# Rescheduling of a hand-synchronised two-layer decoder kernel: sum-of-squares split between Pool and PE, reordered DVE and ACT work, and earlier routing and mixing set-up

A Trainium2 kernel in raw Bass, reviewed for correctness before it was run.

## The reference

~~~python
import jax, jax.numpy as jnp
from jax import lax
import numpy as np
D_MODEL = 1024
BATCH = 1
SEQ = 256
DEPTH = 2
DEC_BATCH = 8
DEC_SEQ = 4
PAST_LEN = 2048
PAGE_SIZE = 128
CHUNK = 128
N_GROUPS_A = 8
D_A = 1024
GROUP_A = D_A // N_GROUPS_A
D_B = 1024
CONV_W = 3
D_PLE = 256
N_KEYS = 128
N_EXPERTS = N_KEYS * N_KEYS
PEER_HEADS = 8
D_QUERY = 256
D_HALF = D_QUERY // 2
TOPK = 16
PEER_BLOCK = 256
EPS = 1e-6
D_IN = 2 * D_A + 3 * D_B + 2 * D_MODEL
kernel_name = 'hybrid_gmlp_shortconv_peer_decoder_step'
def _rmsnorm(x, g):
    xf = x.astype(jnp.float32)
    y = xf * lax.rsqrt(jnp.mean(xf * xf, axis=-1, keepdims=True) + EPS)
    return (y * g.astype(jnp.float32)).astype(x.dtype)
def _chunk_gmlp(u, v, w_s, b_s):
    bsz, L, _ = v.shape
    n_chunks = -(-L // CHUNK)
    pad = n_chunks * CHUNK - L
    vp = jnp.pad(v, ((0, 0), (0, pad), (0, 0)))
    vc = vp.reshape(bsz, n_chunks, CHUNK, N_GROUPS_A, GROUP_A)
    mask = jnp.tril(jnp.ones((CHUNK, CHUNK), dtype=bool))
    w = jnp.where(mask[None], w_s, jnp.zeros_like(w_s))
    s = jnp.einsum('gts,bcsgd->bctgd', w, vc) + b_s.T[None, None, :, :, None]
    s = s.reshape(bsz, n_chunks * CHUNK, D_A)[:, :L]
    return u * s
def _short_conv(xc, prev, conv_w):
    L = xc.shape[1]
    xp = jnp.concatenate([prev.astype(xc.dtype), xc], axis=1)
    y = conv_w[0] * xp[:, :L] + conv_w[1] * xp[:, 1:L + 1] + conv_w[2] * xp[:, 2:]
    return y, xp[:, L:]
def _peer(h, w_q, k1, k2, u_tab, v_tab):
    bsz, L, d = h.shape
    T = bsz * L
    nb = -(-T // PEER_BLOCK)
    hf = jnp.pad(h.reshape(T, d), ((0, nb * PEER_BLOCK - T), (0, 0)))
    hb = hf.reshape(nb, PEER_BLOCK, d)
    def block_fn(xb):
        q = (xb @ w_q).reshape(PEER_BLOCK, PEER_HEADS, D_QUERY)
        s1 = jnp.einsum('thd,kd->thk', q[..., :D_HALF], k1).astype(jnp.float32)
        s2 = jnp.einsum('thd,kd->thk', q[..., D_HALF:], k2).astype(jnp.float32)
        t1, i1 = lax.top_k(s1, TOPK)
        t2, i2 = lax.top_k(s2, TOPK)
        cand = (t1[..., :, None] + t2[..., None, :]).reshape(PEER_BLOCK, PEER_HEADS, TOPK * TOPK)
        ts, ic = lax.top_k(cand, TOPK)
        e1 = jnp.take_along_axis(i1, ic // TOPK, axis=-1)
        e2 = jnp.take_along_axis(i2, ic % TOPK, axis=-1)
        eid = e1 * N_KEYS + e2
        g = jax.nn.softmax(ts, axis=-1)
        ue = u_tab[eid]
        a = jax.nn.gelu(jnp.einsum('thkd,td->thk', ue, xb).astype(jnp.float32))
        ve = v_tab[eid]
        return jnp.einsum('thk,thkd->td', (g * a).astype(xb.dtype), ve)
    out = lax.map(block_fn, hb).reshape(nb * PEER_BLOCK, d)[:T]
    return out.reshape(bsz, L, d)
def _layer(x, pe, conv_prev, ln1, w_in, ln_v, w_s, b_s, conv_w, w_a, w_b, w_o,
           ln2, w_q, k1, k2, u_tab, v_tab, ln3, w_pg, w_ple):
    h = _rmsnorm(x, ln1)
    z = h @ w_in
    idx = [D_A, 2 * D_A, 2 * D_A + D_B, 2 * D_A + 2 * D_B, 2 * D_A + 3 * D_B,
           2 * D_A + 3 * D_B + D_MODEL]
    u, v, bg, cg, xin, ga, gb = jnp.split(z, idx, axis=-1)
    u = jax.nn.gelu(u)
    v = _rmsnorm(jax.nn.gelu(v), ln_v)
    ya = _chunk_gmlp(u, v, w_s, b_s) @ w_a
    yc, conv_new = _short_conv(cg * xin, conv_prev, conv_w)
    yb = (bg * yc) @ w_b
    x = x + (jax.nn.sigmoid(ga) * ya + jax.nn.sigmoid(gb) * yb) @ w_o
    x = x + _peer(_rmsnorm(x, ln2), w_q, k1, k2, u_tab, v_tab)
    x = x + jax.nn.sigmoid(_rmsnorm(x, ln3) @ w_pg) * (pe @ w_ple)
    return x, v, conv_new
def setup_inputs(seed: int = 0) -> dict:
    key = jax.random.key(seed)
    ks = jax.random.split(key, 32)
    f32 = jnp.float32
    nrm = lambda k, s, sc: (jax.random.normal(k, s, f32) * sc).astype(f32)
    gain = lambda k, s: 1.0 + 0.02 * jax.random.normal(k, s, f32)
    return {
        'x_prompt': nrm(ks[0], (BATCH, SEQ, D_MODEL), 1.0),
        'x_sample': nrm(ks[1], (DEC_BATCH, DEC_SEQ, D_MODEL), 1.0),
        'state_conv': nrm(ks[2], (DEPTH, DEC_BATCH, CONV_W - 1, D_B), 1.0),
        'p_prompt': nrm(ks[3], (DEPTH, BATCH, SEQ, D_PLE), 1.0),
        'p_sample': nrm(ks[4], (DEPTH, DEC_BATCH, DEC_SEQ, D_PLE), 1.0),
        'ln1': gain(ks[5], (DEPTH, D_MODEL)),
        'w_in': nrm(ks[6], (DEPTH, D_MODEL, D_IN), D_MODEL ** -0.5),
        'ln_v': gain(ks[7], (DEPTH, D_A)),
        'w_s': nrm(ks[8], (DEPTH, N_GROUPS_A, CHUNK, CHUNK), CHUNK ** -0.5),
        'b_s': gain(ks[9], (DEPTH, N_GROUPS_A, CHUNK)),
        'conv_w': nrm(ks[10], (DEPTH, CONV_W, D_B), CONV_W ** -0.5),
        'w_a': nrm(ks[11], (DEPTH, D_A, D_MODEL), D_A ** -0.5),
        'w_b': nrm(ks[12], (DEPTH, D_B, D_MODEL), D_B ** -0.5),
        'w_o': nrm(ks[13], (DEPTH, D_MODEL, D_MODEL), D_MODEL ** -0.5),
        'ln2': gain(ks[14], (DEPTH, D_MODEL)),
        'w_q': nrm(ks[15], (DEPTH, D_MODEL, PEER_HEADS * D_QUERY), D_MODEL ** -0.5),
        'k1': nrm(ks[16], (DEPTH, N_KEYS, D_HALF), D_HALF ** -0.5),
        'k2': nrm(ks[17], (DEPTH, N_KEYS, D_HALF), D_HALF ** -0.5),
        'u_tab': nrm(ks[18], (DEPTH, N_EXPERTS, D_MODEL), D_MODEL ** -0.5),
        'v_tab': nrm(ks[19], (DEPTH, N_EXPERTS, D_MODEL), PEER_HEADS ** -0.5),
        'ln3': gain(ks[20], (DEPTH, D_MODEL)),
        'w_pg': nrm(ks[21], (DEPTH, D_MODEL, D_MODEL), D_MODEL ** -0.5),
        'w_ple': nrm(ks[22], (DEPTH, D_PLE, D_MODEL), D_PLE ** -0.5),
        'ln_f': gain(ks[23], (D_MODEL,)),
    }
def reference(x_prompt, x_sample, state_conv, p_prompt, p_sample, ln1, w_in, ln_v,
              w_s, b_s, conv_w, w_a, w_b, w_o, ln2, w_q, k1, k2, u_tab, v_tab,
              ln3, w_pg, w_ple, ln_f):
    conv_p0 = jnp.zeros((x_prompt.shape[0], CONV_W - 1, D_B), x_prompt.dtype)
    xp, xs = x_prompt, x_sample
    conv_prompt, conv_sample, v_sample = [], [], []
    for i in range(DEPTH):
        lp = (ln1[i], w_in[i], ln_v[i], w_s[i], b_s[i], conv_w[i], w_a[i], w_b[i], w_o[i],
              ln2[i], w_q[i], k1[i], k2[i], u_tab[i], v_tab[i], ln3[i], w_pg[i], w_ple[i])
        xp, _, cp = _layer(xp, p_prompt[i], conv_p0, *lp)
        xs, vs, cs = _layer(xs, p_sample[i], state_conv[i], *lp)
        conv_prompt.append(cp)
        conv_sample.append(cs)
        v_sample.append(vs)
    y_prompt = _rmsnorm(xp, ln_f)
    y_sample = _rmsnorm(xs, ln_f)
    return (y_prompt, y_sample, jnp.stack(conv_prompt), jnp.stack(conv_sample), jnp.stack(v_sample))
_drawn_inputs = setup_inputs
def setup_inputs(seed=0):
    import zlib
    import numpy as np
    out = dict(_drawn_inputs(seed))
    spreads = {}
    factors = {'ln3': 19.532, 'ln_f': 8.435}
    for name, (base, spread) in spreads.items():
        noise = np.random.default_rng([zlib.crc32(name.encode()), seed]).standard_normal(out[name].shape)
        drawn = base * np.exp(spread * noise) if base else spread * noise
        out[name] = __import__('jax').numpy.asarray(drawn.astype(out[name].dtype))
    for name, factor in factors.items():
        out[name] = (out[name] * factor).astype(out[name].dtype)
    return out
~~~

## The kernel before

This version passed the check below.

Parts that the change does not touch are left out, as marked.

~~~python
import concourse.bass as bass
from concourse import mybir
from contextlib import ExitStack
P = 128
DEPTH = 2
D = 1024
C = D // P
SEQ, DEC_B, DEC_S = 256, 8, 4
DEC = DEC_B * DEC_S
T = SEQ + DEC
CHUNK = 128
GROUPS = 8
HEADS = 8
KEYS = 128
TOPK = 16
D_PLE = 256
CP = D_PLE // P
EPS = 1e-6
TILES = SEQ // P
PER_BLOCK = P // DEC
S_BLOCKS = HEADS // PER_BLOCK
BLOCKS = S_BLOCKS + TILES * HEADS
PAIRS = BLOCKS // 2
PICKS = S_BLOCKS * TOPK
RING = 3
N_EXPERTS = KEYS * KEYS
W_SCALE = 32768.0
W_TINY = 2.0 ** -24
EXT = 2 + SEQ + DEC_B * (2 + DEC_S)
SEGS = ["v", "u", "c", "x", "b", "ga", "gb"]
Q_A = 14
Q_B = 16
Q_O = 18
Q_Q = 20
Q_U = 24
Q_V = Q_U + KEYS // 4
Q_PLE = Q_V + KEYS // 4
Q_PG = Q_PLE + 1
QUADS = Q_PG + 2
UNITS = 4 * QUADS
U_MIX = 16
GROUP = 4
N_GROUPS = SEQ // GROUP
PER_QUAD = N_GROUPS // U_MIX
U_ONLY = 3
U_TOP = KEYS // 4 - U_ONLY - U_MIX
N_FINE = 4 * (U_TOP + U_ONLY)
LOWS = KEYS + 1
E_MIX = 4 * (U_TOP + U_ONLY)
EVACS = UNITS - KEYS
NORMS = 4
SQUARES = 4 * C
OUT_BANK = [4, 5, 6, 7, 2, 3, 4, 5]
PLE_BANK = [0, 0, 6, 2]
PREPS = 8 * C + CP
T_OPS = 4 * C
HALF = KEYS // 8
X_UNITS = C * T // SEQ
X_UPS = 2 * C
# ... lines 60 to 63 left out
ALU = mybir.AluOpType
ACT = mybir.ActivationFunctionType
AX = mybir.AxisListType
LOWEST = -3.0e38
def hybrid_trunk(nc, stream, u_rows, x_in, pe_in, conv_in, gains_in, ws_in, ws_blk_in, bias_in, keys_in,
                 y_out, conv_out, v_out):
    ctx = ExitStack()
    with ctx:
        def sb(name, shape, dt, where=ctx):
            return where.enter_context(nc.sbuf_tensor(name, shape, dt))
        def sem(name):
            return ctx.enter_context(nc.semaphore(name))
# ... lines 76 to 147 left out
        ps = ctx.enter_context(nc.psum_tensor("ps", [P, 8, 512], F32))
# ... lines 149 to 158 left out
        x_keep = nc.dram_tensor("x_keep", (P, C * T), F32, kind="Internal").ap()
# ... lines 160 to 233 left out
        block = ctx.enter_context(nc.Block())
        def flat(ap):
            return ap.rearrange("p a b -> p (a b)")
        def sample(ap):
# ... lines 238 to 258 left out
        def _(pool):
            v_rows = stream.rearrange("k p n -> (k p) n")
            pool.iota(iota[:, :], [[1, P]], base=0, channel_multiplier=0,
                      allow_small_or_imprecise_dtypes=True).then_inc(const_pool, 1)
            pool.wait_ge(const_dve, 3)
            pool.affine_select(ident[:, :], ident[:, :], [[-1, P]], ALU.is_equal, 0.0, base=0,
                               channel_multiplier=1).then_inc(const_pool, 1)
            def sum_chunks(n, order=range(C)):
                acc = sq[:, order[0], :]
                for k in range(1, C):
                    pool.wait_ge(sq_ok, n + k + 1)
                    a = pool.tensor_tensor(acc, acc, sq[:, order[k], :], ALU.add)
                    if k < C - 1:
                        pool.drain()
                a.then_inc(sum_ok, 1)
            with pool.Fori(0, DEPTH) as L:
                sum_chunks(L * SQUARES)
                pool.wait_ge(x_up, L * X_UPS + C)
                pool.sem_inc(passed, 1)
                pool.memset(ws_blk[:, :, :], 0.0)
                pool.drain()
                pool.dma_start(ws[:, :, :], ws_in[bass.ds(L, 1)].rearrange("o p g t -> (o p) g t")
# ... lines 281 to 319 left out
                pool.dma_start(conv_out[bass.ds(L, 1)].rearrange("o p c s -> (o p) (c s)"),
                               flat(after[:, :, :])).then_inc(out_c, 16)
                pool.wait_ge(t_ok, L * T_OPS + 3 * C)
                pool.sem_inc(passed, 1)
                pool.dma_start(keys[:, :, :], keys_in[bass.ds(L, 1)].rearrange("o p h k -> (o p) h k")
                               ).then_inc(keys_got, 16)
                sum_chunks(L * SQUARES + 2 * C)
                pool.wait_ge(evac, L * EVACS + (4 + 4 * Q_Q))
                pool.sem_inc(passed, 1)
                pool.dma_start(x_keep, flat(x[:, :, :])).then_inc(kept, 16)
                pool.wait_ge(lo, L * UNITS + 4 * Q_U + 2)
                pool.sem_inc(passed, 1)
                pool.sem_inc(lo_half, 2)
# ... lines 333 to 335 left out
                with pool.Fori(0, U_TOP + U_ONLY) as i:
                    for j in range(4):
                        pool.wait_ge(hi_half, L * N_FINE + i * 4 + (j + 1))
                        lower((j + 2) % 4, 0, D // 2).then_inc(lo_half, 1)
                        pool.wait_ge(hi, L * UNITS + i * 4 + (4 * Q_U + j + 3))
                        lower((j + 2) % 4, D // 2, D).then_inc(lo, 1)
                def gather(k):
# ... lines 343 to 366 left out
                for k in range(RING - 1, 2 * PICKS):
                    gather(k)
                    if k == PICKS:
                        pool.wait_ge(m_lo, L * KEYS + X_UNITS)
                        pool.sem_inc(passed, 1)
                        pool.dma_start(flat(x[:, :, :]), x_keep).then_inc(back, 16)
                pool.drain()
                sum_chunks(L * SQUARES + 3 * C)
# ... lines 375 to 384 left out
        def _(act):
            for _ in range(4):
                act.nop().then_inc(evac, 1)
            act.wait_ge(const_dve, 3)
            def squares(c):
                act.activation(sq[:, c, :], x[:, c, :], ACT.Square).then_inc(sq_ok, 1)
            act.wait_ge(gains_got, 16)
            for c in range(C):
# ... lines 393 to 399 left out
            with act.Fori(0, DEPTH) as L:
# ... lines 401 to 405 left out
                def split_ple(j):
                    act.wait_ge(raw_in[j], (q0 + Q_PLE) * 16 + 16)
                    act.activation(w_hi[:, j % 2, 0:D // 2], raw[:, j, 0:D // 2], ACT.Copy).then_inc(hi, 1)
                def segment(q_first, quads, evacuate):
                    with act.Fori(0, quads) as i:
                        for j in range(4):
                            act.wait_ge(mm, u0 + i * 4 + (4 * q_first + j + 1))
                            evacuate(i, j).then_inc(evac, 1)
                            split(i + (q_first + (j + 2) // 4), (j + 2) % 4)
                def fine_segment(first, quads, beside=None):
                    with act.Fori(first, first + quads) as i:
                        for j in range(4):
                            k = (j + 2) % 4
                            act.wait_ge(mm_half, L * N_FINE + i * 4 + (j + 1))
                            act.wait_ge(raw_in[k], (q0 + i) * 16 + (16 * (Q_U + (j + 2) // 4) + 16))
                            act.activation(w_hi[:, k % 2, 0:D // 2], raw[:, k, 0:D // 2], ACT.Copy
                                           ).then_inc(hi_half, 1)
                            act.wait_ge(mm, u0 + i * 4 + (4 * Q_U + j + 1))
                            act.activation(w_hi[:, k % 2, D // 2:D], raw[:, k, D // 2:D], ACT.Copy
                                           ).then_inc(hi, 1)
                            act.activation(unit_ap(mat, i * 4 + j), ps[:, j, 0:SEQ], ACT.Gelu_apprx_tanh
                                           ).then_inc(evac, 1)
                            if beside is not None:
                                beside(i * 4 + j)
                def bring_table(func):
                    act.activation(spare[:, :], eps[:, :], func)
                def mean_root(n):
                    bring_table(ACT.Sqrt)
                    act.wait_ge(ss_ok, L * NORMS + n)
                    act.activation(root[:, :], ps[:, 4, 0:T], ACT.Sqrt, bias=eps[:, 0:1],
                                   scale=1.0 / D).then_inc(rt_ok, 1)
                def upper(dst, src, scale=1.0):
                    act.activation(dst, src, ACT.Copy, scale=scale).then_inc(op_hi, 1)
# ... lines 439 to 442 left out
                def to_z(first, func):
                    def evacuate(i, j):
                        return act.activation(unit_ap(z, i * 4 + (first + j)), ps[:, j, 0:T], func)
                    return evacuate
                def step(q, j):
                    act.wait_ge(mm, u0 + q * 4 + (j + 1))
                    split(q + (j + 2) // 4, (j + 2) % 4)
                def gelu(n):
                    emptied(n)
                    return act.activation(unit_ap(z, n), unit_ap(z, n), ACT.Gelu_apprx_tanh)
                step(0, 0)
                step(0, 1)
                mean_root(1)
                gelu(0)
                gelu(1)
                for j in (2, 3):
                    step(0, j)
                    gelu(j)
                for j in range(4):
                    step(1, j)
                    gelu(4 + j)
                act.drain()
                with act.Fori(0, 2) as i:
                    for j in range(4):
                        step(i + 2, j)
                        gelu(i * 4 + (8 + j))
                        act.wait_ge(t_ok, L * T_OPS + i * 4 + (j + 1))
                        upper(unit_ap(b_hi, i * 4 + j), unit_ap(t_op, i * 4 + j))
                        act.activation(unit_ap(sq, i * 4 + j), unit_ap(z, i * 4 + j), ACT.Square).then_inc(sq_ok, 1)
                step(4, 0)
                step(4, 1)
                mean_root(2)
                for j in range(4):
                    if j >= 2:
                        step(4, j)
                    act.activation(z[:, 16 + j, :], ps[:, j, 0:T], ACT.Copy).then_inc(evac, 1)
                segment(5, 1, to_z(20, ACT.Copy))
# ... lines 480 to 542 left out
                for j in range(4):
                    step(Q_Q + 3, j)
                act.wait_ge(out_c, L * 16 + 16)
                act.wait_ge(xs_ok, L + 1)
# ... lines 547 to 551 left out
                                   ps[:, 6 + g % 2, :], ACT.Copy).then_inc(sc_in, 1)
                act.drain()
                act.activation(iota_ps, iota[:, :], ACT.Copy).then_inc(iota_ok, 1)
                act.wait_ge(kept, L * 16 + 16)
                bring_table(ACT.Gelu_apprx_tanh)
                def one_tiles(e, n):
                    return act.activation(mat[:, bass.ds(e, n), :].rearrange("p o t -> p (o t)"),
                                          ones[:, 0:1].to_broadcast([P, n * SEQ]), ACT.Copy)
                fine_segment(0, 1)
                fine_segment(1, U_TOP - 1, lambda u: one_tiles(u + (KEYS - 4 * U_TOP), 1))
                act.wait_ge(top_ok, L + 1)
                act.activation(route[:, 2, :, :], route[:, 2, :, :], ACT.Exp).then_inc(ex_ok, 1)
                bring_table(ACT.Gelu_apprx_tanh)
                fine_segment(U_TOP, U_ONLY - 1)
                act.wait_ge(rT_in, L + 1)
                act.sem_inc(passed, 1)
                below = (KEYS - 4 * (U_TOP - 1) - E_MIX) // 4
                fine_segment(U_TOP + U_ONLY - 1, 1,
                             lambda u: one_tiles((u - (E_MIX - 4)) * below + E_MIX, below))
                act.drain().then_inc(ones_ok, 1)
                def low_halves(g, b, of):
                    act.wait_ge(hot_up, L * N_GROUPS + g + 1)
                    for t in of:
                        act.activation(hots[b][:, 2, t, :], hots[b][:, 0, t, :], ACT.Copy,
                                       scale=routeT[:, 3, bass.ds(g * GROUP + t, 1)]).then_inc(hot_low, 1)
                def mixing_gelu(j):
                    act.activation(ps[:, j, 0:SEQ], ps[:, j, 0:SEQ], ACT.Gelu_apprx_tanh).then_inc(au_ok, 1)
                def mat_upper(e, j):
                    act.activation(h_hi[:, j, 0:SEQ], unit_ap(mat, e), ACT.Copy).then_inc(m_hi, 1)
                low_halves(0, 0, range(GROUP))
                with act.Fori(0, U_MIX - 1) as i:
                    for j in range(4):
                        low_halves(i * PER_QUAD + (j + 1), (j + 1) % 2, range(GROUP // 2))
                        step(i + (Q_U + U_TOP + U_ONLY), j)
                        low_halves(i * PER_QUAD + (j + 1), (j + 1) % 2, range(GROUP // 2, GROUP))
                        mixing_gelu(j)
                for j in range(3):
                    low_halves((U_MIX - 1) * PER_QUAD + (j + 1), (j + 1) % 2, range(GROUP // 2))
                    step(Q_V - 1, j)
                    low_halves((U_MIX - 1) * PER_QUAD + (j + 1), (j + 1) % 2, range(GROUP // 2, GROUP))
                    mixing_gelu(j)
                act.wait_ge(g_used, L * N_GROUPS + (N_GROUPS + 2))
                act.sem_inc(passed, 1)
                act.activation(m_first[:, 0, :], mat[:, 0, :], ACT.Copy).then_inc(m_hi, 1)
                act.wait_ge(mm, u0 + 4 * Q_V)
# ... lines 597 to 600 left out
                act.wait_ge(evac, L * EVACS + (4 + 4 * Q_V))
                act.sem_inc(passed, 1)
                def expert_quads(first, last):
                    with act.Fori(first, last) as i:
# ... lines 605 to 686 left out
            act.activation(spare[:, :], eps[:, :], ACT.Sqrt)
            act.wait_ge(ss_ok, DEPTH * NORMS + 1)
            act.activation(root[:, :], ps[:, 4, 0:T], ACT.Sqrt, bias=eps[:, 0:1], scale=1.0 / D).then_inc(rt_ok, 1)
        @block.vector
        def _(dve):
            dve.memset(ones[:, :], 1.0).then_inc(const_dve, 1)
            dve.memset(ident[:, :], 1.0).then_inc(const_dve, 1)
            dve.memset(eps[:, :], EPS).then_inc(const_dve, 1)
# ... lines 695 to 716 left out
            with dve.Fori(0, DEPTH) as L:
                u0 = dve.snap(L * UNITS)
                def split(q, j):
                    dve.wait_ge(hi, u0 + q * 4 + (j + 1))
                    dve.tensor_tensor(w_lo[:, j % 2, :], raw[:, j, :], w_hi[:, j % 2, :].bitcast(F32),
                                      ALU.subtract).then_inc(lo, 1)
                def ahead(q, j):
                    split(q + (j + 2) // 4, (j + 2) % 4)
                def segment(q_first, quads):
# ... lines 726 to 729 left out
                def gain(kind, c):
                    return gains[:, :, :, :].rearrange("p l k c -> p (l k c)")[:, bass.ds(L * (8 * C) + kind * C + c, 1)]
                def evacuated(quads):
                    dve.wait_ge(evac, L * EVACS + (4 + 4 * quads))
                def inverse_root(n):
                    dve.wait_ge(rt_ok, L * NORMS + n)
                    dve.reciprocal(root[:, :], root[:, :])
                    dve.drain()
                def normalised(kind, c, src):
                    dve.scalar_tensor_tensor(out=unit_ap(t_op, c), in0=unit_ap(src, c), scalar=gain(kind, c),
                                             in1=root[:, :], op0=ALU.mult, op1=ALU.mult).then_inc(t_ok, 1)
                def lower(n, c, hi_of, lo_of, src):
                    dve.wait_ge(op_hi, L * PREPS + n + 1)
                    dve.tensor_tensor(unit_ap(lo_of, c), unit_ap(src, c), unit_ap(hi_of, c).bitcast(F32),
                                      ALU.subtract).then_inc(op_lo, 1)
                def lower_scaled(n, c, kind, hi_of, lo_of):
                    dve.wait_ge(op_hi, L * PREPS + n + 1)
                    dve.scalar_tensor_tensor(out=lo_of[:, c, :], in0=x[:, c, :], scalar=gain(kind, c),
                                             in1=hi_of[:, c, :].bitcast(F32), op0=ALU.mult, op1=ALU.subtract
                                             ).then_inc(op_lo, 1)
                def evacuate(q, j, dst, factor):
                    dve.wait_ge(mm, u0 + q * 4 + (j + 1))
                    dve.tensor_tensor(dst, ps[:, j, 0:T], factor, ALU.mult).then_inc(evac, 1)
                ahead(0, 0)
                ahead(0, 1)
                inverse_root(1)
                evacuate(0, 0, z[:, 0, :], root[:, :])
                evacuate(0, 1, z[:, 1, :], root[:, :])
                for n in range(2, 8):
                    evacuate(n // 4, n % 4, z[:, n, :], root[:, :])
                    ahead(n // 4, n % 4)
                with dve.Fori(0, 2) as i:
                    for j in range(4):
                        evacuate(i + 2, j, unit_ap(z, i * 4 + (8 + j)), root[:, :])
                        normalised(0, i * 4 + j, x)
                        ahead(i + 2, j)
                        lower(i * 4 + (C + j), i * 4 + j, b_hi, b_lo, t_op)
                ahead(4, 0)
                ahead(4, 1)
                inverse_root(2)
                for n in range(2, 8):
                    ahead(4 + n // 4, n % 4)
                    if n < 6:
                        for c in (2 * n - 4, 2 * n - 3):
# ... lines 774 to 808 left out
                for u in range(8):
                    ahead(12 + u // 4, u % 4)
                    if u == 0:
                        tap(1, 7)
# ... lines 813 to 815 left out
                conv_gate(7)
                evacuated(Q_A)
                dve.sem_inc(passed, 1)
                with dve.Fori(0, 2) as i:
                    for j in range(4):
                        evacuate(i + Q_A, j, unit_ap(z, i * 4 + (40 + j)), unit_ap(z, i * 4 + (40 + j)))
                        ahead(i + Q_A, j)
                        dve.wait_ge(op_hi, L * PREPS + i * 4 + (3 * C + j + 1))
                        dve.tensor_tensor(unit_ap(b_lo, i * 4 + j), unit_ap(z, i * 4 + (32 + j)),
                                          unit_ap(b_hi, i * 4 + j).bitcast(F32), ALU.subtract).then_inc(op_lo, 1)
                dve.wait_ge(out_v, L * 16 + 16)
                dve.sem_inc(passed, 1)
                with dve.Fori(0, 2) as i:
                    for j in range(4):
                        evacuate(i + Q_B, j, unit_ap(t_op, i * 4 + j), unit_ap(z, i * 4 + (48 + j)))
                        ahead(i + Q_B, j)
                        dve.wait_ge(evac, L * EVACS + i * 4 + (4 * Q_B + j + 5))
                        dve.tensor_tensor(unit_ap(t_op, i * 4 + j), unit_ap(t_op, i * 4 + j),
                                          unit_ap(z, i * 4 + (40 + j)), ALU.add).then_inc(t_ok, 1)
                        lower(i * 4 + (4 * C + j), i * 4 + j, h_hi, h_lo, t_op)
                for c in range(C):
                    dve.wait_ge(mm, u0 + (4 * Q_O + c + 1))
                    dve.tensor_tensor(x[:, c, :], x[:, c, :], ps[:, c % 4, 0:T], ALU.add).then_inc(evac, 1)
                    ahead(Q_O + c // 4, c % 4)
                    lower_scaled(5 * C + c, c, 2, b_hi, b_lo)
                ahead(Q_Q, 0)
                ahead(Q_Q, 1)
                inverse_root(3)
                evacuate(Q_Q, 0, z[:, 0, :], root[:, :])
                evacuate(Q_Q, 1, z[:, 1, :], root[:, :])
                for j in (2, 3):
                    evacuate(Q_Q, j, z[:, j, :], root[:, :])
                    ahead(Q_Q, j)
                with dve.Fori(0, 2) as i:
                    for j in range(4):
                        evacuate(i + (Q_Q + 1), j, unit_ap(z, i * 4 + (4 + j)), root[:, :])
                        normalised(2, i * 4 + j, x)
                        ahead(i + (Q_Q + 1), j)
                        lower(i * 4 + (6 * C + j), i * 4 + j, h_hi, h_lo, t_op)
                for j in range(4):
                    evacuate(Q_Q + 3, j, z[:, 12 + j, :], root[:, :])
                    ahead(Q_Q + 3, j)
                def top16(pairs):
                    for dst, idx, src, spare in pairs:
# ... lines 860 to 917 left out
                of_all = [P, BLOCKS, TOPK]
                dve.tensor_copy(inverse, route[:, 2, :, 0])
                dve.drain()
                dve.tensor_tensor(route[:, 2, :, :], route[:, 2, :, :], inverse.unsqueeze(2).to_broadcast(of_all),
                                  ALU.subtract)
                dve.drain().then_inc(top_ok, 1)
                dve.wait_ge(ex_ok, L + 1)
                dve.tensor_reduce(total[:, :], route[:, 2, :, :], AX.X, ALU.add)
                dve.drain()
                dve.reciprocal(inverse, total[:, :])
                dve.drain()
                dve.tensor_tensor(route[:, 2, :, :], route[:, 2, :, :], inverse.unsqueeze(2).to_broadcast(of_all),
                                  ALU.mult)
                dve.drain().then_inc(rt_w, 1)
                dve.tensor_copy(share[:, :], flat(route[:, 2, 0:S_BLOCKS, :]))
                dve.wait_ge(rT_ok, L + 1)
                for k in range(2):
                    dve.tensor_copy(routeT[:, k, :], ps[:, 4 + k, 0:SEQ])
                dve.tensor_scalar(w_up[:, :], ps[:, 6, 0:SEQ], W_SCALE, None, ALU.mult)
                dve.drain()
                dve.tensor_copy(routeT[:, 2, :], w_up[:, :])
                dve.drain()
                dve.scalar_tensor_tensor(out=routeT[:, 3, :], in0=ps[:, 6, 0:SEQ], scalar=W_SCALE, in1=routeT[:, 2, :],
                                         op0=ALU.mult, op1=ALU.subtract)
# ... lines 942 to 946 left out
                dve.tensor_copy(share_ps, w_up[:, :])
                dve.drain().then_inc(rT_in, 1)
                def matches(g, b):
                    grid = [P, 2, GROUP, P]
                    dve.tensor_tensor(hots[b][:, 0:2, :, :], iota_ps.unsqueeze(1).unsqueeze(1).to_broadcast(grid),
                                      routeT[:, 0:2, bass.ds(g * GROUP, GROUP)].unsqueeze(3).to_broadcast(grid),
                                      ALU.is_equal).then_inc(hot_eq, 1)
                def shared(g, b):
                    dve.wait_ge(hot_eq, L * N_GROUPS + g + 1)
                    dve.tensor_tensor(hots[b][:, 0, :, :], hots[b][:, 0, :, :],
                                      share_ps[:, bass.ds(g * GROUP, GROUP)].unsqueeze(2).to_broadcast([P, GROUP, P]),
                                      ALU.mult).then_inc(hot_up, 1)
                def spread(i, last=False):
                    for k in range(PER_QUAD):
                        g = i * PER_QUAD + k
                        dve.wait_ge(g_ok, L * N_GROUPS + g + 1)
                        dve.wait_ge(evac, L * EVACS + i * 4 + (4 * (Q_U + U_TOP + U_ONLY) + 4 + k))
                        part = mat[:, :, bass.ds(g * GROUP, GROUP)]
                        dve.tensor_tensor(part, part, ps[:, 4 + k % 2, :].rearrange("p (k e) -> p e k", k=GROUP),
                                          ALU.mult).then_inc(g_used, 1)
                        if not (last and k >= PER_QUAD - 2):
                            matches(g + 2, k % 2)
                            shared(g + 2, k % 2)
                        if not (last and k == PER_QUAD - 1):
                            dve.wait_ge(au_ok, L * (4 * U_MIX) + i * 4 + (k + 1))
                            dve.wait_ge(g_used, L * N_GROUPS + g + 3)
                            tile = unit_ap(mat, i * 4 + (E_MIX + k))
                            dve.tensor_tensor(tile, tile, ps[:, k, 0:SEQ], ALU.mult).then_inc(evac, 1)
                dve.wait_ge(iota_ok, L + 1)
                dve.sem_inc(passed, 1)
                dve.wait_ge(ones_ok, L + 1)
                dve.sem_inc(passed, 1)
                evacuated(Q_U + U_TOP + U_ONLY)
                matches(0, 0)
                matches(1, 1)
                shared(0, 0)
                shared(1, 1)
                with dve.Fori(0, U_MIX - 1) as i:
                    spread(i)
                spread(U_MIX - 1, last=True)
                def last_tile():
                    dve.wait_ge(au_ok, (L + 1) * (4 * U_MIX))
                    dve.wait_ge(g_used, (L + 1) * N_GROUPS + 2)
                    tile = mat[:, KEYS - 1, :]
                    dve.tensor_tensor(tile, tile, ps[:, 3, 0:SEQ], ALU.mult).then_inc(evac, 1)
                def mat_lower(e, j):
                    dve.wait_ge(m_hi, L * KEYS + e + 1)
# ... lines 994 to 1012 left out
                def first_half(u):
                    lower_half(u, 0, lambda: dve.wait_ge(v_hi, L * (KEYS - 2) + (u + 1)), v_lo)
                def second_half(u):
                    lower_half(u, 1, lambda: dve.wait_ge(hi, u0 + (4 * Q_V + u + 3)), lo)
                def landed(k):
                    before = (2 * PICKS - k % RING + RING - 1) // RING
# ... lines 1019 to 1024 left out
                def weighted(k):
                    landed(k)
                    w = act_s[:, k - PICKS:k - PICKS + 1]
                    if k == PICKS:
                        dve.tensor_scalar(acc[:, :], ring[k % RING], w, None, ALU.mult).then_inc(ring_used, 1)
                    else:
                        dve.wait_ge(ring_used, L * (2 * PICKS) + k)
# ... lines 1032 to 1119 left out
                next_lower(C - 1)
            dve.wait_ge(rt_ok, DEPTH * NORMS + 1)
            dve.reciprocal(root[:, :], root[:, :])
            dve.drain()
            for c in range(C):
                dve.scalar_tensor_tensor(out=t_op[:, c, :], in0=x[:, c, :], scalar=gains[:, DEPTH - 1, 7, c:c + 1],
                                         in1=root[:, :], op0=ALU.mult, op1=ALU.mult).then_inc(t_ok, 1)
        @block.tensor
        def _(pe):
            pe.wait_ge(const_dve, 3)
            pe.wait_ge(const_pool, 2)
            def sum_squares(n, acc=0):
                pe.wait_ge(sum_ok, n)
                pe.matmul(ps[:, 4, 0:T], ones[:, :], sq[:, acc, :], start=True, stop=True).then_inc(ss_ok, 1)
            with pe.Fori(0, DEPTH) as L:
                u0 = pe.snap(L * UNITS)
                e0 = pe.snap(L * EVACS)
                def product(out, j, col, rhs_hi, rhs_lo, first, last):
                    wh = w_hi[:, j % 2, col:col + P]
                    wl = w_lo[:, j % 2, col:col + P]
                    pe.matmul(out, wh, rhs_hi, start=first, stop=False)
                    pe.matmul(out, wh, rhs_lo, start=False, stop=False)
                    return pe.matmul(out, wl, rhs_hi, start=False, stop=last)
                def unit(q, j, evac_q, a_hi, a_lo):
                    pe.wait_ge(lo, u0 + q * 4 + (j + 1))
# ... lines 1145 to 1148 left out
                def segment(q_first, quads, a_hi=h_hi, a_lo=h_lo, skipped=0):
                    pe.sem_inc(passed, 1)
                    with pe.Fori(0, quads) as i:
                        for j in range(4):
# ... lines 1153 to 1155 left out
                def first_quad(q, n, skipped=0, a_hi=h_hi, a_lo=h_lo, squares=None,
                               order=range(C), until=(0, 0, 0, 0)):
                    for j in range(4):
                        if until[j]:
                            pe.wait_ge(evac, e0 + ((q - skipped) * 4 + until[j]))
                        pe.wait_ge(lo, u0 + (q * 4 + j + 1))
                        pe.wait_ge(evac, e0 + ((q - skipped) * 4 + j + 1))
                        for k, c in enumerate(order):
                            if j == 0:
                                operand(n + k + 1)
                            m = product(ps[:, j, 0:T], j, c * P, a_hi[:, c, :], a_lo[:, c, :], k == 0, k == C - 1)
                        m.then_inc(mm, 1)
                        if j == 1 and squares is not None:
                            sum_squares(L * NORMS + squares, order[0])
                first_quad(0, 0, squares=1)
                segment(1, 3)
                first_quad(4, C, a_hi=b_hi, a_lo=b_lo, squares=2)
                segment(5, 1, b_hi, b_lo)
                pe.wait_ge(t_ok, L * T_OPS + 2 * C)
                for k in range(3):
                    n = P if k < 2 else DEC
                    if k == 2:
                        pe.wait_ge(tok_ok, L * 3 + 1)
# ... lines 1179 to 1185 left out
                def spatial(g):
                    if g >= 4:
                        pe.wait_ge(s_used, L * GROUPS + (g - 3))
                    out = ps[:, 4 + g % 4, 0:T]
                    pe.matmul(out, ones[0:1, :], bias[0:1, g, :], start=True, stop=False)
                    for k in range(2):
                        pe.matmul(out[:, k * P:k * P + P], v_tok[:, k, g * P:g * P + P], ws[:, g, :],
                                  start=False, stop=False)
                    pe.matmul(out[:, SEQ:T], v_tok[0:DEC, 2, g * P:g * P + P], ws_blk[:, g, :],
                              start=False, stop=True).then_inc(s_ok, 1)
                for u in range(8):
                    unit(8 + u // 4, u % 4, 8 + u // 4, b_hi, b_lo)
# ... lines 1198 to 1207 left out
                pe.wait_ge(keys_got, L * 16 + 16)
                pe.wait_ge(evac, e0 + (4 + 4 * (Q_Q + 4)))
                pe.wait_ge(copies_ok, L + 1)
                for c in range(C):
# ... lines 1212 to 1214 left out
                for r in range(BLOCKS):
# ... lines 1216 to 1218 left out
                    for half in range(2):
# ... lines 1220 to 1225 left out
                        else:
                            tile, head = (r - S_BLOCKS) // HEADS, (r - S_BLOCKS) % HEADS
                            m = pe.matmul(ps[:, 6 + g % 2, at:at + KEYS],
                                          z[:, 2 * head + half, tile * P:tile * P + P], keys[:, half, :],
                                          start=True, stop=True)
                    if r % 2:
                        m.then_inc(sc_ok, 1)
                operand(7 * C)
                def fine_segment(first, quads):
                    pe.sem_inc(passed, 1)
                    with pe.Fori(first, first + quads) as i:
                        for j in range(4):
                            pe.wait_ge(evac, e0 + i * 4 + (4 * Q_U + j + 1))
                            for c in range(C):
                                if c == 0:
                                    pe.wait_ge(lo_half, L * LOWS + i * 4 + (j + 1))
                                if c == C // 2:
                                    m.then_inc(mm_half, 1)
                                    pe.wait_ge(lo, u0 + i * 4 + (4 * Q_U + j + 1))
                                m = product(ps[:, j, 0:SEQ], j, c * P, h_hi[:, c, 0:SEQ], h_lo[:, c, 0:SEQ],
                                            c == 0, c == C - 1)
                            m.then_inc(mm, 1)
                fine_segment(0, U_TOP + U_ONLY - 1)
                pe.wait_ge(rt_w, L + 1)
                for k in range(3):
                    for tile in range(TILES):
                        r = S_BLOCKS + tile * HEADS
                        m = pe.transpose(ps[:, 4 + k, tile * P:tile * P + P],
                                         route[:, k, r:r + HEADS, :].rearrange("p r k -> p (r k)"), ident[:, :])
                m.then_inc(rT_ok, 1)
                fine_segment(U_TOP + U_ONLY - 1, 1)
                def mixing_quad(i, groups_at):
                    done, k = 0, 0
                    for j in range(4):
                        pe.wait_ge(evac, e0 + i * 4 + (4 * (Q_U + U_TOP + U_ONLY) + j + 1))
                        for c in range(C):
                            if c == 0:
                                pe.wait_ge(lo_half, L * LOWS + i * 4 + (N_FINE + j + 1))
                            if c == C // 2:
                                pe.wait_ge(lo, u0 + i * 4 + (4 * (Q_U + U_TOP + U_ONLY) + j + 1))
                            m = product(ps[:, j, 0:SEQ], j, c * P, h_hi[:, c, 0:SEQ], h_lo[:, c, 0:SEQ],
                                        c == 0, c == C - 1)
# ... lines 1268 to 1270 left out
                            if done in groups_at:
                                pe.wait_ge(g_used, L * N_GROUPS + i * PER_QUAD + (k + 1))
                                b = hots[k % 2]
                                for t in range(GROUP):
                                    pe.wait_ge(hot_low, (L * N_GROUPS + i * PER_QUAD) * GROUP + (k * GROUP + t + 1))
                                    out = ps[:, 4 + k % 2, t * P:t * P + P]
                                    pe.matmul(out, b[:, 1, t, :], b[:, 0, t, :], start=True, stop=False)
# ... lines 1278 to 1282 left out
                mixing_quad(U_MIX - 1, [5, 12, 19, 26])
                def expert_unit(q, j, e, first=False, last=False):
                    pe.wait_ge(m_lo, L * KEYS + e + 1)
                    for half in range(2):
# ... lines 1287 to 1345 left out
def kernel(x_prompt, x_sample, state_conv, p_prompt, p_sample, ln1, w_in, ln_v, w_s, b_s, conv_w, w_a, w_b,
# ... lines 1347 to 1405 left out
    ins = [nc.dram_tensor(n, a.shape, F32, kind="ExternalInput").ap() for n, a in arrays.items()]
    shapes = {"y_out": (P, C, T), "conv_out": (DEPTH, P, C, 2 + 2 * DEC_B),
              "v_out": (DEPTH, P, C, DEC)}
    outs = [nc.dram_tensor(n, sh, F32, kind="ExternalOutput").ap() for n, sh in shapes.items()]
# ... lines 1410 to 1418 left out
~~~

## The change

The change shortens several serial stretches. Pool adds only the first six squared chunks, and PE folds in the last two while it sums over partitions. ACT and DVE release weight splits before evacuations and gelus. The routing transposes move one quad earlier, so that the one-hot tiles and the first low halves are built while the last fine quad still runs. The `share` copy moves ahead of `rt_w`, so that `route` is free once the transposes are done.

~~~diff
--- before.py
+++ after.py
@@ -264,12 +264,12 @@
             pool.affine_select(ident[:, :], ident[:, :], [[-1, P]], ALU.is_equal, 0.0, base=0,
                                channel_multiplier=1).then_inc(const_pool, 1)
             def sum_chunks(n, order=range(C)):
                 acc = sq[:, order[0], :]
-                for k in range(1, C):
+                for k in range(1, C - 2):
                     pool.wait_ge(sq_ok, n + k + 1)
                     a = pool.tensor_tensor(acc, acc, sq[:, order[k], :], ALU.add)
-                    if k < C - 1:
+                    if k < C - 3:
                         pool.drain()
                 a.then_inc(sum_ok, 1)
             with pool.Fori(0, DEPTH) as L:
                 sum_chunks(L * SQUARES)
@@ -425,9 +425,9 @@
                                            ).then_inc(hi, 1)
                             act.activation(unit_ap(mat, i * 4 + j), ps[:, j, 0:SEQ], ACT.Gelu_apprx_tanh
                                            ).then_inc(evac, 1)
                             if beside is not None:
-                                beside(i * 4 + j)
+                                beside(i * 4 + j, j)
                 def bring_table(func):
                     act.activation(spare[:, :], eps[:, :], func)
                 def mean_root(n):
                     bring_table(ACT.Sqrt)
@@ -452,16 +452,13 @@
                     return act.activation(unit_ap(z, n), unit_ap(z, n), ACT.Gelu_apprx_tanh)
                 step(0, 0)
                 step(0, 1)
                 mean_root(1)
-                gelu(0)
-                gelu(1)
-                for j in (2, 3):
-                    step(0, j)
-                    gelu(j)
-                for j in range(4):
-                    step(1, j)
-                    gelu(4 + j)
+                for n in range(2, 8):
+                    step(n // 4, n % 4)
+                    gelu(n - 2)
+                gelu(6)
+                gelu(7)
                 act.drain()
                 with act.Fori(0, 2) as i:
                     for j in range(4):
                         step(i + 2, j)
@@ -557,19 +554,16 @@
                 def one_tiles(e, n):
                     return act.activation(mat[:, bass.ds(e, n), :].rearrange("p o t -> p (o t)"),
                                           ones[:, 0:1].to_broadcast([P, n * SEQ]), ACT.Copy)
                 fine_segment(0, 1)
-                fine_segment(1, U_TOP - 1, lambda u: one_tiles(u + (KEYS - 4 * U_TOP), 1))
+                fine_segment(1, U_TOP - 1, lambda u, j: one_tiles(u + (KEYS - 4 * U_TOP), 1))
                 act.wait_ge(top_ok, L + 1)
                 act.activation(route[:, 2, :, :], route[:, 2, :, :], ACT.Exp).then_inc(ex_ok, 1)
                 bring_table(ACT.Gelu_apprx_tanh)
                 fine_segment(U_TOP, U_ONLY - 1)
-                act.wait_ge(rT_in, L + 1)
+                act.wait_ge(rT_ok, L + 1)
                 act.sem_inc(passed, 1)
                 below = (KEYS - 4 * (U_TOP - 1) - E_MIX) // 4
-                fine_segment(U_TOP + U_ONLY - 1, 1,
-                             lambda u: one_tiles((u - (E_MIX - 4)) * below + E_MIX, below))
-                act.drain().then_inc(ones_ok, 1)
                 def low_halves(g, b, of):
                     act.wait_ge(hot_up, L * N_GROUPS + g + 1)
                     for t in of:
                         act.activation(hots[b][:, 2, t, :], hots[b][:, 0, t, :], ACT.Copy,
@@ -577,9 +571,15 @@
                 def mixing_gelu(j):
                     act.activation(ps[:, j, 0:SEQ], ps[:, j, 0:SEQ], ACT.Gelu_apprx_tanh).then_inc(au_ok, 1)
                 def mat_upper(e, j):
                     act.activation(h_hi[:, j, 0:SEQ], unit_ap(mat, e), ACT.Copy).then_inc(m_hi, 1)
-                low_halves(0, 0, range(GROUP))
+                def rest_of_ones(u, j):
+                    if j == 2:
+                        act.wait_ge(rT_in, L + 1)
+                        low_halves(0, 0, range(GROUP))
+                    one_tiles((u - (E_MIX - 4)) * below + E_MIX, below)
+                fine_segment(U_TOP + U_ONLY - 1, 1, rest_of_ones)
+                act.drain().then_inc(ones_ok, 1)
                 with act.Fori(0, U_MIX - 1) as i:
                     for j in range(4):
                         low_halves(i * PER_QUAD + (j + 1), (j + 1) % 2, range(GROUP // 2))
                         step(i + (Q_U + U_TOP + U_ONLY), j)
@@ -753,10 +753,12 @@
                 ahead(0, 0)
                 ahead(0, 1)
                 inverse_root(1)
                 evacuate(0, 0, z[:, 0, :], root[:, :])
+                ahead(0, 2)
                 evacuate(0, 1, z[:, 1, :], root[:, :])
-                for n in range(2, 8):
+                evacuate(0, 2, z[:, 2, :], root[:, :])
+                for n in range(3, 8):
                     evacuate(n // 4, n % 4, z[:, n, :], root[:, :])
                     ahead(n // 4, n % 4)
                 with dve.Fori(0, 2) as i:
                     for j in range(4):
@@ -827,12 +829,12 @@
                 dve.sem_inc(passed, 1)
                 with dve.Fori(0, 2) as i:
                     for j in range(4):
                         evacuate(i + Q_B, j, unit_ap(t_op, i * 4 + j), unit_ap(z, i * 4 + (48 + j)))
-                        ahead(i + Q_B, j)
                         dve.wait_ge(evac, L * EVACS + i * 4 + (4 * Q_B + j + 5))
                         dve.tensor_tensor(unit_ap(t_op, i * 4 + j), unit_ap(t_op, i * 4 + j),
                                           unit_ap(z, i * 4 + (40 + j)), ALU.add).then_inc(t_ok, 1)
+                        ahead(i + Q_B, j)
                         lower(i * 4 + (4 * C + j), i * 4 + j, h_hi, h_lo, t_op)
                 for c in range(C):
                     dve.wait_ge(mm, u0 + (4 * Q_O + c + 1))
                     dve.tensor_tensor(x[:, c, :], x[:, c, :], ps[:, c % 4, 0:T], ALU.add).then_inc(evac, 1)
@@ -841,12 +843,13 @@
                 ahead(Q_Q, 0)
                 ahead(Q_Q, 1)
                 inverse_root(3)
                 evacuate(Q_Q, 0, z[:, 0, :], root[:, :])
+                ahead(Q_Q, 2)
                 evacuate(Q_Q, 1, z[:, 1, :], root[:, :])
-                for j in (2, 3):
-                    evacuate(Q_Q, j, z[:, j, :], root[:, :])
-                    ahead(Q_Q, j)
+                evacuate(Q_Q, 2, z[:, 2, :], root[:, :])
+                evacuate(Q_Q, 3, z[:, 3, :], root[:, :])
+                ahead(Q_Q, 3)
                 with dve.Fori(0, 2) as i:
                     for j in range(4):
                         evacuate(i + (Q_Q + 1), j, unit_ap(z, i * 4 + (4 + j)), root[:, :])
                         normalised(2, i * 4 + j, x)
@@ -927,10 +930,10 @@
                 dve.reciprocal(inverse, total[:, :])
                 dve.drain()
                 dve.tensor_tensor(route[:, 2, :, :], route[:, 2, :, :], inverse.unsqueeze(2).to_broadcast(of_all),
                                   ALU.mult)
+                dve.tensor_copy(share[:, :], flat(route[:, 2, 0:S_BLOCKS, :]))
                 dve.drain().then_inc(rt_w, 1)
-                dve.tensor_copy(share[:, :], flat(route[:, 2, 0:S_BLOCKS, :]))
                 dve.wait_ge(rT_ok, L + 1)
                 for k in range(2):
                     dve.tensor_copy(routeT[:, k, :], ps[:, 4 + k, 0:SEQ])
                 dve.tensor_scalar(w_up[:, :], ps[:, 6, 0:SEQ], W_SCALE, None, ALU.mult)
@@ -973,15 +976,15 @@
                             tile = unit_ap(mat, i * 4 + (E_MIX + k))
                             dve.tensor_tensor(tile, tile, ps[:, k, 0:SEQ], ALU.mult).then_inc(evac, 1)
                 dve.wait_ge(iota_ok, L + 1)
                 dve.sem_inc(passed, 1)
-                dve.wait_ge(ones_ok, L + 1)
-                dve.sem_inc(passed, 1)
-                evacuated(Q_U + U_TOP + U_ONLY)
                 matches(0, 0)
                 matches(1, 1)
                 shared(0, 0)
                 shared(1, 1)
+                dve.wait_ge(ones_ok, L + 1)
+                dve.sem_inc(passed, 1)
+                evacuated(Q_U + U_TOP + U_ONLY)
                 with dve.Fori(0, U_MIX - 1) as i:
                     spread(i)
                 spread(U_MIX - 1, last=True)
                 def last_tile():
@@ -1127,11 +1130,14 @@
         @block.tensor
         def _(pe):
             pe.wait_ge(const_dve, 3)
             pe.wait_ge(const_pool, 2)
-            def sum_squares(n, acc=0):
+            def sum_squares(n):
                 pe.wait_ge(sum_ok, n)
-                pe.matmul(ps[:, 4, 0:T], ones[:, :], sq[:, acc, :], start=True, stop=True).then_inc(ss_ok, 1)
+                pe.matmul(ps[:, 4, 0:T], ones[:, :], sq[:, 0, :], start=True, stop=False)
+                pe.wait_ge(sq_ok, n * C)
+                pe.matmul(ps[:, 4, 0:T], ones[:, :], sq[:, C - 2, :], start=False, stop=False)
+                pe.matmul(ps[:, 4, 0:T], ones[:, :], sq[:, C - 1, :], start=False, stop=True).then_inc(ss_ok, 1)
             with pe.Fori(0, DEPTH) as L:
                 u0 = pe.snap(L * UNITS)
                 e0 = pe.snap(L * EVACS)
                 def product(out, j, col, rhs_hi, rhs_lo, first, last):
@@ -1165,9 +1171,9 @@
                                 operand(n + k + 1)
                             m = product(ps[:, j, 0:T], j, c * P, a_hi[:, c, :], a_lo[:, c, :], k == 0, k == C - 1)
                         m.then_inc(mm, 1)
                         if j == 1 and squares is not None:
-                            sum_squares(L * NORMS + squares, order[0])
+                            sum_squares(L * NORMS + squares)
                 first_quad(0, 0, squares=1)
                 segment(1, 3)
                 first_quad(4, C, a_hi=b_hi, a_lo=b_lo, squares=2)
                 segment(5, 1, b_hi, b_lo)
@@ -1244,17 +1250,17 @@
                                     pe.wait_ge(lo, u0 + i * 4 + (4 * Q_U + j + 1))
                                 m = product(ps[:, j, 0:SEQ], j, c * P, h_hi[:, c, 0:SEQ], h_lo[:, c, 0:SEQ],
                                             c == 0, c == C - 1)
                             m.then_inc(mm, 1)
-                fine_segment(0, U_TOP + U_ONLY - 1)
+                fine_segment(0, U_TOP + 1)
                 pe.wait_ge(rt_w, L + 1)
                 for k in range(3):
                     for tile in range(TILES):
                         r = S_BLOCKS + tile * HEADS
                         m = pe.transpose(ps[:, 4 + k, tile * P:tile * P + P],
                                          route[:, k, r:r + HEADS, :].rearrange("p r k -> p (r k)"), ident[:, :])
                 m.then_inc(rT_ok, 1)
-                fine_segment(U_TOP + U_ONLY - 1, 1)
+                fine_segment(U_TOP + 1, U_ONLY - 1)
                 def mixing_quad(i, groups_at):
                     done, k = 0, 0
                     for j in range(4):
                         pe.wait_ge(evac, e0 + i * 4 + (4 * (Q_U + U_TOP + U_ONLY) + j + 1))
~~~

## The check

The check is the build for the chip, then a run in the instruction-level simulator with its race detector on. The run must end, and the outputs must be finite and agree with the reference within bounds. The ways it can end:

A. it passes
B. a data race: two accesses to the same memory (SBUF, PSUM or DRAM) that nothing orders, a PSUM bank conflict among them
C. a semaphore race: a wait that different increments can meet, or an increment or clear that is not ordered with a wait and can change what the wait sees
D. deadlock or hang: instructions wait on each other for ever, whether the build finds the cycle, the simulator stops, or the run times out
E. NaN or inf turns up in an output or on the way
F. wrong values: finite, but they differ from the reference by more than the check allows
G. a read of memory that was never written or still holds another tile's data, or an access out of bounds
H. the build refuses the kernel: no space, an operand or instruction that the hardware rules do not allow, or a check of the builder such as low-precision accumulation
I. the chip stops the program with an error

## The review, before the run

**Sum of squares.**
- Pool now stops at k = 5, and `a.then_inc(sum_ok, 1)` still fires once per norm.
- PE then waits `sq_ok >= n * C`. With n = L*4 + s this is L*SQUARES + s*C, exactly the count of the last square of that norm.
- Before ACT writes `sq` again it first waits `ss_ok`. That increment sits on the third matmul, so ACT does not overwrite chunks 6 and 7 early.
- `sum_ok` now arrives two squares earlier, so the guard of bank 4 is worth a second look. `OUT_BANK[6]` is 4, but `first_quad` waits `operand(n + k + 1)` for all eight chunks before `sum_squares`. That wait follows the DVE read of bank 4.
- Every visible `sum_chunks` call uses the default order, so hard-coding chunks 0, C-2 and C-1 matches. The start/stop flags form one group in one bank.

**Early `ahead` calls.**
- `ahead(0, 2)` writes `w_lo[:, 0]` before DVE has waited for unit 2.
- It waits for `hi` 5, which ACT raises only after `mm` 3, so PE has finished with that half.
- DVE is by then past `inverse_root(1)`, so PE's `sum_squares` is done and its unit 2 needs only `lo` 3 and the initial `evac` credit: there is no cycle.
- The same argument covers `Q_Q`.
- In the `Q_B` loop the add still waits for its own `evac` count, and releasing `t_ok` before `ahead` removes a dependency.
- Gelus 6 and 7 still precede `act.drain()`.

**Fine segments.**
- U_TOP = 13 and U_ONLY = 3. PE runs 14 + 2 quads, 16 as before.
- `rt_w` needs `ex_ok`, which ACT gives after quad 12. PE can finish quad 13 without `rt_w`, so nothing cycles.
- In quad 15 ACT waits `rT_in` and `hot_up` at j = 2. DVE now issues `matches` and `shared` before `dve.wait_ge(ones_ok, L + 1)`, so this does not deadlock.
- `spread` still follows `ones_ok` and `evacuated`. The `hot_low` order is unchanged.
- PE and ACT use banks 0 to 3 there, while DVE reads the routing banks above them.
- Both `beside` callables take two arguments.

**Earlier writes into `mat`.**
- With `below` = 4, quad 15 fills units 64 to 79 with ones. Units 64 to 71, and gelu tiles 60 to 62, are now written after `rT_ok` instead of `rT_in`.
- Between those two points DVE still uses `w_up`. If `w_up` shared those bytes there would be a race; its allocation is not shown.
- `route` itself is covered, because its last readers come before `rT_ok`.

**The `share` copy: least trusted.** The new order on DVE is:
- `dve.tensor_tensor(route[:, 2, :, :], ..., ALU.mult)`
- `dve.tensor_copy(share[:, :], flat(route[:, 2, 0:S_BLOCKS, :]))`
- `dve.drain().then_inc(rt_w, 1)`

The multiply writes 18*16 = 288 elements per partition. The very next DVE instruction reads the first 32 of them, with neither a drain nor a semaphore wait between.

Before the change, the drain that raises `rt_w` stood between the two. It now orders the copy only against what comes later.

The Trainium skill's "VectorE: DVE Perf Modes" page says that program order on DVE does not make a read after write safe, and reports stale reads between two consecutive operations.

The rest of the kernel follows that rule:
- `dve.reciprocal(inverse, total[:, :])` is followed by a drain.
- Each `w_up` step shown is drained before it is read.
- `shared` waits for its own engine's `hot_eq`.
- `weighted` waits for its own `ring_used`.

Such waits would be pointless if DVE order alone satisfied the detector. The pair is therefore an unordered write and read of `route`, met in the first layer. A simulator that executes in order may still give the right numbers, so the race report should come before any value error.

Chances: A 0.19, B 0.73, C 0.01, D 0.02, E 0.01, F 0.02, G 0.01, H 0.01, I 0.00.

Forecast: B

## The result

The version failed with a data race.

~~~text
RaceCondition: Single-core race (core 0)
READ(route) without proper synchronization with prior op WRITE(route) which is DVE instruction #663, but this READ is only synchronized with DVE instructions through #662.
Prior Instruction I-5410 : DVE TensorTensor out=[dt.float32@route_set+576:[[864, 128], [1, 288]]] in=[dt.float32@route_set+576:[[864, 128], [1, 288]], dt.float32@ps_set+3328:[[4096, 128], [1, 18], [0, 16]]] op=AluOpType.mult 
Current Instruction I-5411 : DVE TensorCopy out=[dt.float32@share_set:[[32, 128], [1, 32]]] in=[dt.float32@route_set+576:[[864, 128], [1, 32]]] 
~~~

## The repair

A later version passed the same check. Against the failing version:

~~~diff
--- before.py
+++ after.py
@@ -925,18 +925,19 @@
                                   ALU.subtract)
                 dve.drain().then_inc(top_ok, 1)
                 dve.wait_ge(ex_ok, L + 1)
                 dve.tensor_reduce(total[:, :], route[:, 2, :, :], AX.X, ALU.add)
                 dve.drain()
                 dve.reciprocal(inverse, total[:, :])
                 dve.drain()
                 dve.tensor_tensor(route[:, 2, :, :], route[:, 2, :, :], inverse.unsqueeze(2).to_broadcast(of_all),
                                   ALU.mult)
+                dve.drain()
                 dve.tensor_copy(share[:, :], flat(route[:, 2, 0:S_BLOCKS, :]))
                 dve.drain().then_inc(rt_w, 1)
                 dve.wait_ge(rT_ok, L + 1)
                 for k in range(2):
                     dve.tensor_copy(routeT[:, k, :], ps[:, 4 + k, 0:SEQ])
                 dve.tensor_scalar(w_up[:, :], ps[:, 6, 0:SEQ], W_SCALE, None, ALU.mult)
                 dve.drain()
                 dve.tensor_copy(routeT[:, 2, :], w_up[:, :])
                 dve.drain()
@@ -978,18 +979,19 @@
                 dve.wait_ge(iota_ok, L + 1)
                 dve.sem_inc(passed, 1)
                 matches(0, 0)
                 matches(1, 1)
                 shared(0, 0)
                 shared(1, 1)
                 dve.wait_ge(ones_ok, L + 1)
                 dve.sem_inc(passed, 1)
                 evacuated(Q_U + U_TOP + U_ONLY)
+                dve.sem_inc(passed, 1)
                 with dve.Fori(0, U_MIX - 1) as i:
                     spread(i)
                 spread(U_MIX - 1, last=True)
                 def last_tile():
                     dve.wait_ge(au_ok, (L + 1) * (4 * U_MIX))
                     dve.wait_ge(g_used, (L + 1) * N_GROUPS + 2)
                     tile = mat[:, KEYS - 1, :]
                     dve.tensor_tensor(tile, tile, ps[:, 3, 0:SEQ], ALU.mult).then_inc(evac, 1)
                 def mat_lower(e, j):
~~~

## Which parts matter

Each of these was run through the same check:

- only the part of the repair at lines 934 to 934 (from `dve.tensor_copy(share[:, :], flat(route[:, 2, 0:S_BLOCKS, :]))`) of the failing version: passed the check
- only the part of the repair at lines 987 to 987 (from `with dve.Fori(0, U_MIX - 1) as i:`) of the failing version: failed with a data race, as before

## Why

**The fault.** The change moved the `share` copy in front of the drain that raises `rt_w`. DVE's order became:

- `dve.tensor_tensor(route[:, 2, :, :], route[:, 2, :, :], inverse.unsqueeze(2).to_broadcast(of_all), ALU.mult)`
- `dve.tensor_copy(share[:, :], flat(route[:, 2, 0:S_BLOCKS, :]))`
- `dve.drain().then_inc(rt_w, 1)`

The copy reads what the multiply has just written, and nothing stands between the two: no drain, no semaphore wait, no other DVE instruction.

**How the message comes about.** BLOCKS is 18 and TOPK is 16, so one plane of `route` holds 288 floats per partition and plane 2 starts at 576. The tool names exactly that write, `route_set+576:[[864, 128], [1, 288]]`. S_BLOCKS is 2, so the copy reads the first 2 * 16 = 32 floats of the plane, printed as `route_set+576:[[864, 128], [1, 32]]`. All 32 lie inside the 288 written.

The two instructions carry consecutive numbers, I-5410 and I-5411. The multiply is DVE instruction #663, and the copy "is only synchronized with DVE instructions through #662". The earlier `dve.drain()` after the reciprocal orders what came before the multiply, not the multiply itself. Program order on the engine did not satisfy the detector here.

Before the change, `dve.drain().then_inc(rt_w, 1)` stood between multiply and copy. It signals PE, but it was also the only ordering of this write and this read. After the move it orders the copy only against later work.

**The repair.** The added `dve.drain()` between multiply and copy removes the fault. That part alone passed the check. It cures the ordering and does not merely quiet the checker, since the copy now starts only after the multiply has finished. The drain that raises `rt_w` stays after the copy, so `rt_w` still means that both are complete.

The added `dve.sem_inc(passed, 1)` after `evacuated(Q_U + U_TOP + U_ONLY)` has nothing to do with this failure. Alone, it still failed with a data race, and the check passes without it.

The run with the drain alone also shows that the rest of the change passes this check: the split sum of squares, the earlier `ahead` calls, the earlier transposes and the ACT wait on `rT_ok`.

**Not settled.**
- Moving the copy back behind the `rt_w` drain would also order it after the multiply; not run. ACT now proceeds on `rT_ok`, which does not follow from a copy placed there. Whether that would matter depends on what shares memory with `route`, and the allocation is left out.
- The run stopped at the race, so it does not show whether the output values would have been right.
- The message names no layer in words, though its #663 is what counting DVE's instructions up to the multiply gives in the first layer.

## On a chip

The Trainium skill's page "VectorE: DVE Perf Modes" says that the engine's own pipeline flush does not make a same-engine read after write safe, and reports stale reads between consecutive DVE operations, so the order is not guaranteed on a chip. The copy case measured there was stale in the last columns written (about 32 in bf16), whereas this copy reads the first 32 of 288 fp32 columns, so wrong values in `share` are possible but nothing shown establishes them.

## The review in hindsight

The forecast was right, and so was the place: the section "The `share` copy: least trusted" names the two instructions that the tool printed.

The deciding step was to list the new DVE order and ask what stood between write and read: "with neither a drain nor a semaphore wait between". The arithmetic, 288 written and the first 32 read, matches the message. The review then backed its view of the detector with the kernel's own habits, such as the drain after `dve.reciprocal(inverse, total[:, :])` and `shared` waiting on its own engine's `hot_eq`.

Its other open doubt, that `w_up` might share bytes with units of `mat` written after `rT_ok`, did not show up: with only the drain added, the version passes.

One small flaw is that it cited the skill's stale reads in general terms, without noting that the measured copy was stale in its tail while this one reads the head. That bears on the harm on a chip, not on the forecast. That the pair was "met in the first layer" is not said in words by the message, but its count, #663, agrees with it.

## What to carry to other kernels

When an instruction is moved across a drain or a signalling instruction, list every pair that the drain used to order, including pairs on the same engine. A drain written to raise a semaphore for another engine may also be the only thing between a write and the next read on its own engine. In hand-synchronised code, treat two adjacent DVE instructions where the second reads what the first wrote as unordered, and check whether an explicit drain, or a wait that follows, directly or through another engine, from a semaphore that the first one raises on completion, stands between them.
